# A change to a kernel

A Trainium2 kernel in Tile. Each change is traced through the code before it is run; then its result is given, and at the end why.

## The inputs

From the reference program:

~~~python
D_MODEL = 1024
BATCH = 1
SEQ = 512
DEPTH = 2
N_MIXERS = 2
GRID_W = 64
NA_HEADS = 16
NA_HEAD_DIM = D_MODEL // NA_HEADS
NA_WIN_ROWS = 8
NA_WIN_COLS = 16
FN_GROUPS = 8
FN_GROUP_DIM = D_MODEL // FN_GROUPS
D_FF = ((8 * D_MODEL // 3 + 127) // 128) * 128
CONV_W = 3
LN_EPS = 1e-5
ALPHA = (2.0 * DEPTH) ** 0.25
BETA = (8.0 * DEPTH) ** -0.25
N_NA_LAYERS = (DEPTH + 1) // 2
N_FN_LAYERS = DEPTH // 2
kernel_name = "hybrid_natten_fnet_convffn_deepnorm_adaln"
_drawn_inputs = setup_inputs
def setup_inputs(seed: int = 0) -> dict:
    key = jax.random.key(seed)
    ks = jax.random.split(key, 20)
    D, F = D_MODEL, D_FF
    nrm = lambda k, shape, s: jax.random.normal(k, shape, jnp.float32) * s
    x = nrm(ks[0], (BATCH, SEQ, D), 1.0)
    c = nrm(ks[1], (BATCH, D), 1.0)
    ada_w = nrm(ks[2], (DEPTH, D, 6 * D), 0.1 * D ** -0.5)
    ada_b = nrm(ks[3], (DEPTH, 6 * D), 0.01)
    w_qk = nrm(ks[4], (N_NA_LAYERS, D, 2 * D), D ** -0.5)
    w_v = nrm(ks[5], (N_NA_LAYERS, D, D), BETA * D ** -0.5)
    na_w_qkv = jnp.concatenate([w_qk, w_v], axis=-1)
    na_rpb = nrm(ks[6], (N_NA_LAYERS, NA_HEADS, 2 * NA_WIN_ROWS - 1, 2 * NA_WIN_COLS - 1), 0.02)
    na_w_o = nrm(ks[7], (N_NA_LAYERS, D, D), BETA * D ** -0.5)
    fn_w_o = nrm(ks[8], (N_FN_LAYERS, D, D), BETA * D ** -0.5)
    ln1_g = 1.0 + nrm(ks[9], (DEPTH, D), 0.01)
    ln1_b = nrm(ks[10], (DEPTH, D), 0.01)
    ffn_w_up = nrm(ks[11], (DEPTH, D, 2 * F), BETA * D ** -0.5)
    ffn_conv_w = nrm(ks[12], (DEPTH, CONV_W, F), CONV_W ** -0.5)
    ffn_conv_b = nrm(ks[13], (DEPTH, F), 0.01)
    ffn_w_down = nrm(ks[14], (DEPTH, F, D), BETA * F ** -0.5)
    ln2_g = 1.0 + nrm(ks[15], (DEPTH, D), 0.01)
    ln2_b = nrm(ks[16], (DEPTH, D), 0.01)
    return {"x": x, "c": c, "ada_w": ada_w, "ada_b": ada_b,
            "na_w_qkv": na_w_qkv, "na_rpb": na_rpb, "na_w_o": na_w_o, "fn_w_o": fn_w_o,
            "ln1_g": ln1_g, "ln1_b": ln1_b,
            "ffn_w_up": ffn_w_up, "ffn_conv_w": ffn_conv_w, "ffn_conv_b": ffn_conv_b, "ffn_w_down": ffn_w_down,
            "ln2_g": ln2_g, "ln2_b": ln2_b}
def setup_inputs(seed=0):
    import zlib
    import numpy as np
    out = dict(_drawn_inputs(seed))
    spreads = {}
    factors = {'ada_b': 8.0,
     'na_rpb': 64.0,
     'ln1_g': 41.861,
     'ln1_b': 43.613,
     'ffn_conv_b': 32.971,
     'ln2_g': 49.964,
     'ln2_b': 53.336}
    for name, (base, spread) in spreads.items():
        noise = np.random.default_rng([zlib.crc32(name.encode()), seed]).standard_normal(out[name].shape)
        drawn = base * np.exp(spread * noise) if base else spread * noise
        out[name] = __import__('jax').numpy.asarray(drawn.astype(out[name].dtype))
    for name, factor in factors.items():
        out[name] = (out[name] * factor).astype(out[name].dtype)
    return out
~~~

## The kernel

This version passes the check below. Parts that the changes do not touch are left out, as marked.

~~~python
import math
from contextlib import ExitStack
import concourse.bass as bass
import concourse.tile as tile
from concourse import mybir
from concourse.bass import AP
from concourse.masks import make_identity
from concourse._compat import with_exitstack
F32 = mybir.dt.float32
F32R = mybir.dt.float32r
AF = mybir.ActivationFunctionType
ALU = mybir.AluOpType
P = 128
D = 1024
KT = D // P
S = 512
ST = S // P
F = 2816
FT = F // P
HEADS = 16
PAIRS = HEADS // 2
HD = 64
GROUPS = 8
DEPTH = 2
ALPHA = (2.0 * DEPTH) ** 0.25
LN_EPS = 1e-5
GELU_C = 0.044715
RPB_W = 32
RPB_H = 15 * RPB_W
RPB_PAD = 32
NBIAS = 264
COL_C = 0
COL_ADAB = 8
COL_LNG = COL_ADAB + DEPTH * 6 * KT
COL_LNB = COL_LNG + DEPTH * 2 * KT
COL_CW = COL_LNB + DEPTH * 2 * KT
COL_CB = COL_CW + DEPTH * 3 * FT
NCOLS = COL_CB + DEPTH * FT
ROW_GATE = 0
ROW_LNG = 4
ROW_LNB = 8
@with_exitstack
def tile_hybrid_encoder(ctx: ExitStack, tc: tile.TileContext, xT, x, cols_d, rows_d, ada0, ada_w, wqk0, wqk, wv,
                        wo, fnwo, up, down, rpb, mask_d, cas_seq, cas_ch, out):
    nc = tc.nc
    V, A, G, T = nc.vector, nc.scalar, nc.gpsimd, nc.tensor
    const = ctx.enter_context(tc.tile_pool(name="const", bufs=1))
    big = ctx.enter_context(tc.tile_pool(name="big", bufs=31))
    wraw = ctx.enter_context(tc.tile_pool(name="wraw", bufs=4))
    wsp = ctx.enter_context(tc.tile_pool(name="wsp", bufs=4))
    tmp = ctx.enter_context(tc.tile_pool(name="tmp", bufs=5))
    sml = ctx.enter_context(tc.tile_pool(name="sml", bufs=6))
    psum = ctx.enter_context(tc.tile_pool(name="psum", bufs=8, space=bass.MemoryType.PSUM))
    def bigt(shape, dtype, name):
        return big.tile(shape, dtype, tag="big", name=name)
    def bank(name, aux=False):
        if aux:
            return psum.tile([P, 512], F32, tag="aux", name=name, bufs=2)
        return psum.tile([P, 512], F32, tag="bank", name=name, bufs=6)
    def after(ins):
        return tc.issue_after(ins.ins)
    def f32(ap):
        return ap.bitcast(F32)
    def mm(o, lhsT, rhs, start, stop):
        return T.matmul(o, lhsT=lhsT, rhs=rhs, start=start, stop=stop)
    def mm3(o, lh, ll, rh, rl, start, stop):
        mm(o, lh, rh, start, False)
        mm(o, lh, rl, False, False)
        return mm(o, ll, rh, False, stop)
    cols = const.tile([P, NCOLS], F32, name="cols")
    nc.sync.dma_start(out=cols, in_=cols_d)
    ident = const.tile([P, P], F32, name="ident")
    make_identity(nc, ident)
    ones_r = const.tile([P, P], F32R, name="ones_r")
    G.memset(f32(ones_r), 1.0)
    mhalf = const.tile([P, 1], F32, name="mhalf")
    G.memset(mhalf, -0.5)
    def adab(l, v):
        o = COL_ADAB + (l * 6 + v) * KT
        return cols[:, o : o + KT]
    def lncol(base, l, i):
        o = base + (l * 2 + i) * KT
        return cols[:, o : o + KT]
    cs = const.tile([P, KT], F32, name="cs")
    ccol = cols[:, COL_C : COL_C + KT]
    A.activation(out=cs, in_=ccol, func=AF.Exp, scale=-1.0)
    V.tensor_scalar(out=cs, in0=cs, scalar1=1.0, scalar2=None, op0=ALU.add)
    V.reciprocal(out=cs, in_=cs)
    V.tensor_tensor(out=cs, in0=cs, in1=ccol, op=ALU.mult)
    def ada_accumulate(l, v, result):
        acc = None
        for k in range(KT):
            raw = wraw.tile([P, D], F32, tag="raw", name=f"ada_{l}_{v}_{k}")
            nc.sync.dma_start(out=raw, in_=ada_w[l, k * P : (k + 1) * P, v * D : (v + 1) * D])
            if k == 0:
                acc = bigt([P, D], F32, f"acc_{l}_{v}")
                V.tensor_scalar(out=acc, in0=raw, scalar1=cs[:, 0:1], scalar2=None, op0=ALU.mult)
            else:
                V.scalar_tensor_tensor(out=acc, in0=raw, scalar=cs[:, k : k + 1], in1=acc, op0=ALU.mult,
                                       op1=ALU.add)
            if k == KT - 1:
                result[(l, v)] = acc
            yield
    def ada_row_sums(acc, name):
        res = []
        for h in range(2):
            a = acc[:, h * 512 : (h + 1) * 512]
            hi = tmp.tile([P, 512], F32R, tag="t", name=f"{name}_hi{h}")
            lo = tmp.tile([P, 512], F32R, tag="t", name=f"{name}_lo{h}")
            A.copy(out=hi, in_=a)
            V.tensor_tensor(out=lo, in0=a, in1=f32(hi), op=ALU.subtract)
            b = bank(f"{name}_{h}", aux=True)
            mm(b, ones_r, hi, True, False)
            mm(b, ones_r, lo, False, True)
            res.append(b)
        return res
    def ada_cols(accs, l, v, name):
        bs = ada_row_sums(accs[(l, v)], name)
        col = sml.tile([P, KT], F32, tag="adacol", name=f"{name}_col")
        for h in range(2):
            t = tmp.tile([P, 4, P], F32, tag="t", name=f"{name}_d{h}")
            V.tensor_tensor(out=t, in0=bs[h].rearrange("p (k q) -> p k q", q=P),
                            in1=ident.unsqueeze(1).to_broadcast([P, 4, P]), op=ALU.mult)
            V.tensor_reduce(out=col[:, 4 * h : 4 * h + 4], in_=t, axis=mybir.AxisListType.X, op=ALU.add)
        V.tensor_tensor(out=col, in0=col, in1=adab(l, v), op=ALU.add)
        return col
    def bcast_row(r, name):
        t = bigt([P, D], F32, name)
        nc.sync.dma_start(out=t, in_=rows_d[r : r + 1, :].to_broadcast([P, D]))
        return t
    def gate_row(accs, l, v, name):
        row = bcast_row(ROW_GATE + 2 * l + (0 if v == 2 else 1), f"{name}_row")
        bs = ada_row_sums(accs[(l, v)], name)
        for h in range(2):
            r = row[:, h * 512 : (h + 1) * 512]
            V.scalar_tensor_tensor(out=r, in0=bs[h], scalar=1.0, in1=r, op0=ALU.add, op1=ALU.add)
        return row
    def modulation(sh, sc, ln, name):
        m = const.tile([P, 2 * KT], F32, name=f"mod_{name}")
        sp, bp = m[:, :KT], m[:, KT:]
        V.tensor_scalar(out=sc, in0=sc, scalar1=1.0, scalar2=None, op0=ALU.add)
        V.tensor_tensor(out=sp, in0=sc, in1=lncol(COL_LNG, *ln), op=ALU.mult)
        V.tensor_tensor(out=bp, in0=sc, in1=lncol(COL_LNB, *ln), op=ALU.mult)
        V.tensor_tensor(out=bp, in0=bp, in1=sh, op=ALU.add)
        return m
    class Stream:
        def __init__(self):
            self.specs, self.raws, self.tiles, self.row = [], [], [], {}
        def add(self, src, shape, fold=None, tag="w", eng=None):
            self.specs.append((src, shape, fold, tag, eng or V))
            return len(self.specs) - 1
        def load(self, upto):
            while len(self.raws) <= min(upto, len(self.specs) - 1):
                i = len(self.raws)
                raw = wraw.tile(self.specs[i][1], F32, tag="raw", name=f"raw{i}")
                nc.sync.dma_start(out=raw, in_=self.specs[i][0])
                self.raws.append(raw)
        def emit(self, upto):
            while len(self.tiles) <= min(upto, len(self.specs) - 1):
                i = len(self.tiles)
                _, shape, fold, tag, eng = self.specs[i]
                self.load(i)
                raw = self.raws[i]
                if fold is not None:
                    G.tensor_tensor(out=raw, in0=raw, in1=self.row[fold], op=ALU.mult)
                if tag == "w":
                    hi = wsp.tile(shape, F32R, tag="hi", name=f"hi{i}")
                    lo = wsp.tile(shape, F32R, tag="lo", name=f"lo{i}")
                else:
                    hi = bigt(shape, F32R, f"hi{i}")
                    lo = bigt(shape, F32R, f"lo{i}")
                A.copy(out=hi, in_=raw)
                eng.tensor_tensor(out=lo, in0=raw, in1=f32(hi), op=ALU.subtract)
                self.tiles.append((hi, lo))
        def get(self, i):
            self.emit(i)
            t = self.tiles[i]
            return t
    W = Stream()
    AHEAD = 3
    X = [const.tile([P, D], F32, name=f"x{s}") for s in range(ST)]
    def statistics(s, banks):
        st = sml.tile([P, 2, 6], F32, tag="st", name="st")
        for h in range(2):
            xs = X[s][:, h * 512 : (h + 1) * 512]
            V.tensor_tensor(out=xs, in0=banks[h], in1=xs, op=ALU.add)
            V.bn_stats(out=st[:, h, :], in_=xs)
        mv = sml.tile([P, 2], F32, tag="mv", name="mv")
        V.bn_aggr(out=mv, in_=st)
        ve = sml.tile([P, 1], F32, tag="ve", name="ve")
        V.tensor_scalar(out=ve, in0=mv[:, 1:2], scalar1=LN_EPS, scalar2=None, op0=ALU.add)
        y = sml.tile([P, 1], F32, tag="y", name="y")
        power = G.tensor_tensor(out=y, in0=ve, in1=mhalf, op=ALU.pow)
        q = sml.tile([P, 1], F32, tag="q", name="q")
        V.tensor_scalar(out=q, in0=y, scalar1=y, scalar2=ve, op0=ALU.mult, op1=ALU.mult)
        V.tensor_scalar(out=q, in0=q, scalar1=-0.5, scalar2=1.5, op0=ALU.mult, op1=ALU.add)
        V.tensor_tensor(out=y, in0=y, in1=q, op=ALU.mult)
        return mv, y, power
    def normalise(s, banks):
        mv, y, power = statistics(s, banks)
        last = V.tensor_scalar(out=X[s], in0=X[s], scalar1=mv[:, 0:1], scalar2=y, op0=ALU.subtract, op1=ALU.mult)
        return power, last
    def alpha_rows(l, i, name):
        g = bcast_row(ROW_LNG + 2 * l + i, f"{name}_g")
        b = bcast_row(ROW_LNB + 2 * l + i, f"{name}_b")
        A.mul(g, g, ALPHA)
        A.mul(b, b, ALPHA)
        return g, b
    def residual(s, rows, eng=G):
        eng.tensor_tensor(out=X[s], in0=X[s], in1=rows[0], op=ALU.mult)
        eng.tensor_tensor(out=X[s], in0=X[s], in1=rows[1], op=ALU.add)
    def new_u(name):
        uh = [bigt([P, 2, S], F32R, f"{name}h{j}") for j in range(4)]
        ul = [bigt([P, 2, S], F32R, f"{name}l{j}") for j in range(4)]
        return uh, ul
    def transpose_tile(s, mod, u):
        uh, ul = u
        c = slice(s * P, (s + 1) * P)
        for h in range(2):
            b = bank("tr", aux=True)
            for j in range(4):
                k = 4 * h + j
                T.transpose(out=b[:, j * P : (j + 1) * P], in_=X[s][:, k * P : (k + 1) * P], identity=ident)
            t = tmp.tile([P, 4, P], F32, tag="t", name="ut")
            for j in range(4):
                k = 4 * h + j
                A.activation(out=t[:, j, :], in_=b[:, j * P : (j + 1) * P], func=AF.Identity,
                             scale=mod[:, k : k + 1], bias=mod[:, KT + k : KT + k + 1])
            for j2 in range(2):
                q = 2 * h + j2
                tv = t[:, 2 * j2 : 2 * j2 + 2, :]
                A.copy(out=uh[q][:, :, c], in_=tv)
                V.tensor_tensor(out=ul[q][:, :, c], in0=tv, in1=f32(uh[q][:, :, c]), op=ALU.subtract)
    iqk, iv0, iv1 = {}, [], []
    iqk0 = []
    for j in range(4):
        iqk0.append(W.add(wqk0[j], [P, 2, 384], eng=G))
        iv0.append(W.add(wv[0, j], [P, 2, 512], eng=G))
    iqk[1] = [None, W.add(wqk[PAIRS + 1], [P, KT, P], eng=G)]
    iv1 = [W.add(wv[1, j], [P, 2, 512]) for j in range(4)]
    for p in range(2, PAIRS):
        iqk[p] = [W.add(wqk[p], [P, KT, P], eng=G), W.add(wqk[PAIRS + p], [P, KT, P], eng=G)]
    iwo = [W.add(wo[k * P : (k + 1) * P, :], [P, D], fold=(0, 2), tag="w" if k < 4 else "big") for k in range(KT)]
    iup, idn = {}, {}
    LAST = 8
    iup[0] = [[W.add(up[0, f, j], [P, KT, P]) for j in range(2)] for f in range(FT)]
    idn[0] = [W.add(down[0, f * P : (f + 1) * P, :], [P, D], fold=(0, 5),
                    tag="big" if FT - LAST <= f < FT - LAST + 4 else "w") for f in range(FT)]
    ifn = [W.add(fnwo[k * P : (k + 1) * P, :], [P, D], fold=(1, 2), tag="w" if k < 4 else "big") for k in range(KT)]
    iup[1] = [[W.add(up[1, f, j], [P, KT, P]) for j in range(2)] for f in range(FT)]
    idn[1] = [W.add(down[1, f * P : (f + 1) * P, :], [P, D], fold=(1, 5),
                    tag="big" if FT - LAST <= f < FT - LAST + 4 else "w") for f in range(FT)]
    accs = {}
    u0 = new_u("u0")
    mod0 = const.tile([P, 2 * KT], F32, name="mod0")
    vb = [bank(f"v0_{kb}") for kb in range(4)]
    qb, kb_, qb1 = bank("q0"), bank("k0"), bank("q1", aux=True)
    xt = {}
    def load_chunk(k):
        raws = []
        n = 2 if k == 0 else 4
        for h in range(2):
            raw = bigt([P, 4, 256], F32, f"ada0_{k}_{h}")
            for i in range(0, 4, n):
                nc.sync.dma_start(out=raw[:, i : i + n, :], in_=ada0[k, :, 4 * h + i : 4 * h + i + n, :])
            raws.append(raw)
        if k % 2 == 0:
            xt[k // 2] = bigt([P, 2, S], F32, f"xt{k // 2}")
# ... lines 269 to 274 left out
        elif k % 2 == 0:
            W.load(iv0[k // 2])
        return raws
    accq, redq, done = {}, {}, {}
    def cond_first():
        acc, red = tmp.tile([P, 256], F32, tag="t", name="acc00"), bank("red", aux=True)
        for i in range(KT):
            r = raws[0][i // 4][:, i % 4, :]
            if i < 4:
                for b in range(2):
                    mm(red[:, b : b + 1], r[:, b * P : (b + 1) * P], cs[:, i : i + 1], i == 0 and b == 0, False)
            elif i == 4:
                V.tensor_scalar(out=acc, in0=r, scalar1=cs[:, i : i + 1], scalar2=None, op0=ALU.mult)
            else:
                V.scalar_tensor_tensor(out=acc, in0=r, scalar=cs[:, i : i + 1], in1=acc, op0=ALU.mult, op1=ALU.add)
        for b in range(2):
            mm(red[:, b : b + 1], acc[:, b * P : (b + 1) * P], f32(ones_r[:, 0:1]), False, b == 1)
        redq[0] = red
    def cond_accumulate(k):
        pair = tmp.tile([P, 2, 256], F32, tag="t", name="acc0")
        acc = [pair[:, j, :] for j in range(2)]
        for i in range(KT):
            r, o = raws[k][i // 4][:, i % 4, :], acc[i % 2]
            if i < 2:
                V.tensor_scalar(out=o, in0=r, scalar1=cs[:, i : i + 1], scalar2=None, op0=ALU.mult)
            else:
                V.scalar_tensor_tensor(out=o, in0=r, scalar=cs[:, i : i + 1], in1=o, op0=ALU.mult, op1=ALU.add)
        accq[k] = acc[0]
        return V.tensor_tensor(out=acc[0], in0=acc[0], in1=acc[1], op=ALU.add)
    def cond_reduce(k):
        acc, red = accq.pop(k), bank("red", aux=True)
        for b in range(2):
            mm(red[:, b : b + 1], acc[:, b * P : (b + 1) * P], f32(ones_r[:, 0:1]), True, True)
        redq[k] = red
    def cond_finish(k):
        red = redq.pop(k)
        V.tensor_tensor(out=mod0[:, KT + k : KT + k + 1], in0=red[:, 0:1], in1=adab(0, 0)[:, k : k + 1], op=ALU.add)
        done["mod"] = V.scalar_tensor_tensor(out=mod0[:, k : k + 1], in0=red[:, 1:2], scalar=1.0,
                                             in1=adab(0, 1)[:, k : k + 1], op0=ALU.add, op1=ALU.add)
        x_ = xt[k // 2][:, k % 2, :]
        uh, ul = u0[0][k // 2][:, k % 2, :], u0[1][k // 2][:, k % 2, :]
        scale, bias = mod0[:, k : k + 1], mod0[:, KT + k : KT + k + 1]
        if k == 0:
            t = tmp.tile([P, S], F32, tag="t", name="u00")
# ... lines 319 to 324 left out
        return V.tensor_tensor(out=ul, in0=x_, in1=f32(uh), op=ALU.subtract)
    def first_qk(k):
        uh, ul = u0[0][k // 2][:, k % 2, :], u0[1][k // 2][:, k % 2, :]
        wh, wl = (t[:, k % 2, :] for t in W.get(iqk0[k // 2]))
        for n, (w, u) in enumerate(((wh, uh), (wh, ul), (wl, uh))):
            for m, (b, step) in enumerate(((qb, -1), (kb_, 1), (qb1, -1))):
                mm(b, w[:, m * P : (m + 1) * P], u[:, ::step], k == 0 and n == 0, k == KT - 1 and n == 2)
    def first_v(k):
        uh, ul = u0[0][k // 2][:, k % 2, :], u0[1][k // 2][:, k % 2, :]
        vh, vl = W.get(iv0[k // 2])
        for n, (u, w) in enumerate(((uh, vh), (ul, vh), (uh, vl))):
            for kb in range(4):
                mm(vb[kb], u[:, kb * P : (kb + 1) * P], w[:, k % 2, :], k == 0 and n == 0, k == KT - 1 and n == 2)
    raws = [load_chunk(k) for k in range(3)]
# ... lines 339 to 360 left out
    PT = []
# ... lines 362 to 369 left out
    QK = {}
    ao = {}
    def evict_split(hi, lo, b, scale=None):
        if scale is None:
            done["act"] = A.copy(out=hi, in_=b)
            done["dve"] = V.tensor_tensor(out=lo, in0=b, in1=f32(hi), op=ALU.subtract)
        else:
            A.mul(hi, b, scale)
            V.scalar_tensor_tensor(out=lo, in0=b, scalar=scale, in1=f32(hi), op0=ALU.mult, op1=ALU.subtract)
    def evict_v(c, banks):
        for kb in range(4):
            t = bigt([P, 1024], F32R, f"v{c}_{kb}")
            t4 = t.rearrange("p (a b c) -> p a b c", b=4, c=64)
            evict_split(t4[:, :, 0:4:3, :], t4[:, :, 1:3, :], banks[kb].rearrange("p (a b c) -> p a b c", b=2, c=64))
            Vt[(c, kb)] = t
    def evict_qk(p, qbank, kbank):
        q = bigt([P, 2, S], F32R, f"q{p}")
        k = bigt([P, 2, S], F32R, f"k{p}")
        ends = qbank.rearrange("p (a c) -> p a c", c=64)[:, 0:8:7, :]
        q2 = q.rearrange("p t (a c) -> p t a c", c=64)
        evict_split(q[:, 0, 0:384], q[:, 1, 0:384], qbank[:, 64:448], HD ** -0.5)
        evict_split(q2[:, 0, 6:8, :], q2[:, 1, 6:8, :], ends, HD ** -0.5)
        evict_split(k[:, 0, :], k[:, 1, :], kbank)
        QK[p] = (q, k)
# ... lines 394 to 408 left out
    def proj_v1():
        banks = [bank(f"v1_{kb}") for kb in range(4)]
        for j in range(4):
            vh, vl = W.get(iv1[j])
            for i in range(2):
                uh, ul = u0[0][j][:, i, :], u0[1][j][:, i, :]
                k = 2 * j + i
                for kb in range(4):
                    c = slice(kb * P, (kb + 1) * P)
                    mm3(banks[kb], uh[:, c], ul[:, c], vh[:, i, :], vl[:, i, :], k == 0, k == KT - 1)
        evict_v(1, banks)
    def qcols(j):
        return lambda t, h, r: t[r, h, (3 - j) * P : (4 - j) * P]
    def kcols(j):
        if j == 0:
            return lambda t, h, r: t[r, h, :].rearrange("p (a c) -> p a c", c=P)[:, 0:4:3, :]
        return lambda t, h, r: t[r, h, (j - 1) * P : (j + 1) * P]
    def make_bias(head):
        bx = tmp.tile([P, NBIAS], F32, tag="bx", name=f"bx{head}", bufs=2)
# ... lines 428 to 431 left out
        bm = tmp.tile([P, 2, 256], F32, tag="t", name=f"bm{head}")
        G.tensor_tensor(out=bm[:, 1, :].rearrange("p (m k c) -> p m k c", m=4, c=8),
                        in0=bx[:, 0:256].rearrange("p (k m c) -> p m k c", m=4, c=8),
                        in1=mask[:, 1, :].rearrange("p (m k c) -> p m k c", m=4, c=8), op=ALU.add)
# ... lines 436 to 442 left out
    def scores(p):
        q, k = QK[p]
        heads = (2 * p, 2 * p + 1)
        rows = (slice(0, 64), slice(64, P))
        bm = [make_bias(h) for h in heads]
        pt = [bigt([P, 4, 256], F32, f"p{h}") for h in heads]
        mx, nmx, rs = ([sml.tile([P, 4], F32, tag=n, name=n) for _ in heads] for n in ("mx", "nmx", "rs"))
        for half in range(2):
            b = [bank(f"s{h}_{half}") for h in heads]
            for jj in range(2):
                j = 2 * half + jj
                qc, kc = qcols(j), kcols(j)
                for n, (x, y) in enumerate(((0, 0), (0, 1), (1, 0))):
                    for hh, r in enumerate(rows):
                        mm(b[hh][:, jj * 256 : (jj + 1) * 256], qc(q, x, r), kc(k, y, r), n == 0, n == 2)
            for hh in range(2):
                for jj in range(2):
                    j = 2 * half + jj
                    V.tensor_tensor_reduce(out=pt[hh][:, j, :], in0=b[hh][:, jj * 256 : (jj + 1) * 256],
                                           in1=bm[hh][:, min(j, 1), :], op0=ALU.add, op1=ALU.max, scale=1.0,
                                           scalar=-3.0e38, accum_out=mx[hh][:, j : j + 1])
        for hh in range(2):
            V.tensor_scalar(out=nmx[hh], in0=mx[hh], scalar1=-1.0, scalar2=None, op0=ALU.mult)
            for j in range(4):
                ex = A.activation(out=pt[hh][:, j, :], in_=pt[hh][:, j, :], func=AF.Exp, scale=1.0,
                                  bias=nmx[hh][:, j : j + 1], accum_out=rs[hh][:, j : j + 1])
            rec = V.reciprocal(out=rs[hh], in_=rs[hh])
            for j in range(4):
                norm = G.tensor_scalar(out=pt[hh][:, j, :], in0=pt[hh][:, j, :], scalar1=rs[hh][:, j : j + 1],
                                       scalar2=0.0, op0=ALU.mult, op1=ALU.add)
            probs[heads[hh]] = pt[hh]
        return ex, rec, norm
    OUT_AT = {0: 0, 1: 64, 2: 192, 3: 256}
    def transpose_probs(p):
        for hh in range(2):
            head = 2 * p + hh
            pt = probs.pop(head)
            ph, pl = PT[hh]
            b0, b1 = bank(f"pt{head}_0"), bank(f"pt{head}_1")
            for o, j, f, rows in ((b0[:, 64:192], 1, 0, slice(0, P)), (b0[:, 192:256], 0, 0, slice(64, P)),
                                  (b0[:, 256:384], 2, 0, slice(0, P)), (b0[:, 384:512], 1, 128, slice(0, P)),
                                  (b1[:, 0:128], 3, 0, slice(0, P)), (b1[:, 128:256], 2, 128, slice(0, P)),
                                  (b1[:, 256:320], 0, 128, slice(0, 64)), (b1[:, 320:448], 3, 128, slice(0, P))):
                T.transpose(out=o, in_=pt[rows, j, f : f + P], identity=ident[rows, rows])
            evict_split(ph[:, 64:512], pl[:, 64:512], b0[:, 64:512])
            evict_split(ph[:, 512:960], pl[:, 512:960], b1[:, 0:448])
    def weigh_values(p):
        t = bigt([P, 2, S], F32R, f"ao{p}")
        for hh in range(2):
            b = bank(f"av{p}_{hh}")
            h = (2 * p + hh) % 8
            for n, kb in enumerate((0, 3, 1, 2)):
                v = Vt[(p // 4, kb)][:, h * P : (h + 1) * P]
                o = OUT_AT[kb]
                for m, z in enumerate(PT[hh]):
                    mm(b[:, o : o + 256], v, z[:, kb * 256 : (kb + 1) * 256][:, ::-1], n == 0 and m == 0,
                       n == 3 and m == 1)
            r, r_lo = slice(64 * hh, 64 * hh + 64), slice(64 - 64 * hh, P - 64 * hh)
            bv = b.rearrange("p (h r c) -> p r h c", h=8, c=8)
            tv = t.rearrange("p t (r h c) -> p t r h c", h=8, c=8)
            d = tmp.tile([P, 8, 8, 8], F32, tag="t", name="avd")
            A.copy(out=tv[r, 0], in_=bv[r])
            V.tensor_tensor(out=d[r], in0=bv[r], in1=f32(tv[r, 0]), op=ALU.subtract)
            done["dve"] = V.tensor_tensor(out=tv[r, 1], in0=bv[r_lo], in1=d[r], op=ALU.add)
        ao[p] = t
    ada_list = [(0, 2), (0, 4), (0, 3), (0, 5), (1, 1), (1, 0), (1, 2), (1, 4), (1, 3), (1, 5)]
    def ada_iter():
        for l, v in ada_list:
            yield from ada_accumulate(l, v, accs)
    ada = ada_iter()
    def ada_step(n):
        for _ in range(n):
            next(ada, None)
    evict_qk(0, qb, kb_)
    evict_v(0, vb)
    ex, rec, norm = scores(0)
    W.emit(iv1[3])
    ADA = [12, 3, 3, 3, 3, 2, 0]
    with after(rec):
        ada_step(ADA[0])
    W.emit(iqk[2][1])
    for s in range(ST):
        nc.sync.dma_start(out=X[s], in_=x[s * P : (s + 1) * P, :])
    for i in range(PAIRS - 1):
        last_mm = proj_qk(i + 1)
        if i == 0:
            proj_v1()
        if i < 4:
            with after(norm):
                G.tensor_scalar(out=X[i], in0=X[i], scalar1=ALPHA, scalar2=0.0, op0=ALU.mult, op1=ALU.add)
        with after(last_mm):
            if i == 0:
                W.row[(0, 2)] = gate_row(accs, 0, 2, "g1_0")
            transpose_probs(i)
        if i + 2 == PAIRS:
            with after(done["act"]), after(done["dve"]):
                W.emit(iwo[3])
        ex, rec, norm = scores(i + 1)
        weigh_values(i)
        with after(ex), after(norm):
            if i + 3 < PAIRS:
                W.emit(iqk[i + 3][1])
        if i > 0:
            with after(done["dve"]):
                ada_step(ADA[i])
    ob = {}
    def wo_part(s, ks, st, sp):
        if st:
            ob[s] = [bank(f"wo{s}_{h}", aux=s == 0) for h in range(2)]
        c = slice(s * P, (s + 1) * P)
        for h in range(2):
            hs = slice(h * 512, (h + 1) * 512)
            for n, k in enumerate(ks):
                wh, wl = W.get(iwo[k])
                mm3(ob[s][h], ao[k][:, 0, c], ao[k][:, 1, c], wh[:, hs], wl[:, hs], st and n == 0,
                    sp and n == len(ks) - 1)
    def ffn(l, u, rows_in, finish, steps):
        uh, ul = u[0]
        hs = []
        def products(f, bs, half, js=(0, 1)):
            c = slice(0, S) if half is None else slice(256 * half, 256 * half + 256)
            for j in js:
                wh, wl = W.get(iup[l][f][j])
                for k in range(KT):
                    mm3(bs[j][:, c], wh[:, k, :], wl[:, k, :], uh[k // 2][:, k % 2, c], ul[k // 2][:, k % 2, c],
                        k == 0, k == KT - 1)
        def activate(f, bs):
            a, g = bs
            cw = [cols[:, COL_CW + (l * 3 + j) * FT + f :][:, 0:1] for j in range(3)]
            cb = cols[:, COL_CB + l * FT + f :][:, 0:1]
            t = tmp.tile([P, S], F32, tag="t", name="conv")
            A.activation(out=t, in_=a, func=AF.Identity, scale=cw[1], bias=cb)
            V.scalar_tensor_tensor(out=t[:, 1:], in0=a[:, : S - 1], scalar=cw[0], in1=t[:, 1:], op0=ALU.mult,
                                   op1=ALU.add)
            V.scalar_tensor_tensor(out=t[:, : S - 1], in0=a[:, 1:], scalar=cw[2], in1=t[:, : S - 1], op0=ALU.mult,
                                   op1=ALU.add)
            q = tmp.tile([P, S], F32, tag="t", name="gel")
            A.activation(out=q, in_=t, func=AF.Square)
            V.scalar_tensor_tensor(out=q, in0=q, scalar=1.0 / GELU_C, in1=t, op0=ALU.add, op1=ALU.mult)
            A.activation(out=q, in_=q, func=AF.Tanh, scale=GELU_C * math.sqrt(2.0 / math.pi))
            V.scalar_tensor_tensor(out=t, in0=q, scalar=1.0, in1=t, op0=ALU.add, op1=ALU.mult)
            V.scalar_tensor_tensor(out=t, in0=t, scalar=0.5, in1=g, op0=ALU.mult, op1=ALU.mult)
            h = bigt([P, 2, S], F32R, f"h{l}_{f}")
            A.copy(out=h[:, 0, :], in_=t)
            V.tensor_tensor(out=h[:, 1, :], in0=t, in1=f32(h[:, 0, :]), op=ALU.subtract)
            hs.append(h)
        mod = u[1]
        finish(0)
        finish(1)
        transpose_tile(0, mod, u[0])
        finish(2)
        transpose_tile(1, mod, u[0])
        power, last = finish(3)
        W.emit(iup[l][1][1])
        pre = [[bank(f"up{f}_{j}") for j in range(2)] for f in range(2)]
        products(0, pre[0], 0, (0, 1))
        transpose_tile(2, mod, u[0])
        products(1, pre[1], 0, (0,))
        transpose_tile(3, mod, u[0])
        products(1, pre[1], 0, (1,))
        for f in range(FT):
            if f < 2:
                bs = pre[f]
                products(f, bs, 1)
            else:
                bs = [bank(f"up{f}_{j}") for j in range(2)]
                products(f, bs, None)
            W.emit(iup[l][f][1] + AHEAD if f < FT - 2 else iup[l][FT - 1][1])
            if f < ST:
                with after(power):
                    residual(f, rows_in)
            with after(last):
                steps(f)
            activate(f, bs)
        return hs
    def down_proj(l, hs, order, steps, finish):
        bs = {s: [bank(f"dn{s}_{h}", aux=s == order[0]) for h in range(2)] for s in order}
        n0 = FT - LAST
        for f in range(n0):
            W.emit(idn[l][f] + AHEAD)
            wh, wl = W.get(idn[l][f])
            for s in order:
                c = slice(s * P, (s + 1) * P)
                for h in range(2):
                    cs_ = slice(h * 512, (h + 1) * 512)
                    mm3(bs[s][h], hs[f][:, 0, c], hs[f][:, 1, c], wh[:, cs_], wl[:, cs_], f == 0, False)
            steps(f)
        W.emit(idn[l][FT - 1])
        for s in order:
            c = slice(s * P, (s + 1) * P)
            for h in range(2):
                cs_ = slice(h * 512, (h + 1) * 512)
                for f in range(n0, FT):
                    wh, wl = W.get(idn[l][f])
                    mm3(bs[s][h], hs[f][:, 0, c], hs[f][:, 1, c], wh[:, cs_], wl[:, cs_], False, f == FT - 1)
            finish(s, bs[s])
    W.emit(iwo[5])
    wo_part(0, range(4), True, False)
    wo_part(1, range(4), True, False)
    transpose_probs(PAIRS - 1)
    wo_part(2, range(4), True, False)
    weigh_values(PAIRS - 1)
    with after(norm):
        W.emit(iwo[KT - 1])
    m1 = modulation(ada_cols(accs, 0, 3, "sh2_0"), ada_cols(accs, 0, 4, "sc2_0"), (0, 0), "ffn0")
    wo_part(3, range(4), True, False)
    W.emit(iup[0][0][1])
    rows = alpha_rows(0, 0, "ln1_0")
    def finish_wo(s):
        wo_part(s, range(4, KT), False, True)
        return normalise(s, ob[s])
    fst = {}
    def steps_up0(f):
        if f > 2:
            ada_step(2)
        if f == 14:
            W.row[(0, 5)] = gate_row(accs, 0, 5, "g2_0")
        if f == FT - 1:
            W.emit(idn[0][0] + 1)
            m = modulation(ada_cols(accs, 1, 0, "sh1_1"), ada_cols(accs, 1, 1, "sc1_1"), (0, 1), "fn")
            fst["mod"] = m
            fst["scale"] = const.tile([P, KT], F32, name="sp_f")
            V.tensor_scalar(out=fst["scale"], in0=m[:, :KT], scalar1=1.0 / S, scalar2=None, op0=ALU.mult)
    hs = ffn(0, (new_u("u1"), m1), rows, finish_wo, steps_up0)
    mod_f, sp_f = fst["mod"], fst["scale"]
    eo = {}
    def split_const(src, shape, name):
        raw = wraw.tile(shape, F32, tag="raw", name=f"{name}_raw")
        nc.sync.dma_start(out=raw, in_=src)
        hi = bigt(shape, F32R, f"{name}_h")
        lo = bigt(shape, F32R, f"{name}_l")
        A.copy(out=hi, in_=raw)
        V.tensor_tensor(out=lo, in0=raw, in1=f32(hi), op=ALU.subtract)
        return hi, lo
    def steps_dn0(f):
        ada_step(1)
        if f == 8:
            fst["seq"] = split_const(cas_seq, [P, 2, 2, 256], "cseq")
            fst["ch"] = split_const(cas_ch, [P, 2, P], "cch")
        if f == 10:
            fst["rows"] = alpha_rows(0, 1, "ln2_0")
    def butterfly(s, banks):
        normalise(s, banks)
        if s == 0:
            W.row[(1, 2)] = gate_row(accs, 1, 2, "g1_1")
        if s == 2:
            fst["m3"] = modulation(ada_cols(accs, 1, 3, "sh2_1"), ada_cols(accs, 1, 4, "sc2_1"), (1, 0), "ffn1")
        if s < 2:
            return
        t = s - 2
        for sign in range(2):
            eo[(sign, t)] = (bigt([P, D], F32R, f"eo{sign}{t}h"), bigt([P, D], F32R, f"eo{sign}{t}l"))
        for h in range(2):
            c = slice(h * 512, (h + 1) * 512)
            for sign, op in ((0, ALU.add), (1, ALU.subtract)):
                hi, lo = eo[(sign, t)]
                w = tmp.tile([P, 512], F32, tag="t", name="bf")
                eng = V if h == 0 else G
                ins = eng.tensor_tensor(out=w, in0=X[t][:, c], in1=X[t + 2][:, c], op=op)
                A.copy(out=hi[:, c], in_=w)
                V.tensor_tensor(out=lo[:, c], in0=w, in1=f32(hi[:, c]), op=ALU.subtract)
        fst["last"] = ins
    down_proj(0, hs, (0, 2, 1, 3), steps_dn0, butterfly)
    sq, ch = fst["seq"], fst["ch"]
    hb = {}
    def seq_part(g, t):
        if t == 0:
            hb[g] = bank(f"fs{g}", aux=g >= 6)
        for par in range(2):
            e = eo[(par, t)]
            c = slice(g * P, (g + 1) * P)
            mm3(hb[g][:, par * 256 : par * 256 + 256], e[0][:, c], e[1][:, c], sq[0][:, t, par, :], sq[1][:, t, par, :],
                t == 0 and par == 0, t == 1 and par == 1)
    yt = {}
    hq = {}
    def channel_input(g):
        hh = bigt([P, 514], F32R, f"fh{g}")
        hl = bigt([P, 514], F32R, f"fl{g}")
        b = hb.pop(g)
        sc = sp_f[:, g : g + 1]
        t0 = sml.tile([P, 1], F32, tag="t0", name="t0")
        V.tensor_scalar(out=t0, in0=b[:, 0:1], scalar1=sc, scalar2=mod_f[:, KT + g : KT + g + 1], op0=ALU.mult,
                        op1=ALU.add)
        src = b.rearrange("p (two k) -> p two k", two=2)
        halves = [AP(tensor=z.tensor, offset=z.offset, ap=[z.ap[0], [258, 2], [1, 256]]) for z in (hh, hl)]
        first = [AP(tensor=z.tensor, offset=z.offset, ap=[z.ap[0], [256, 2]]) for z in (hh, hl)]
        A.mul(halves[0], src, sc)
        V.scalar_tensor_tensor(out=halves[1], in0=src, scalar=sc, in1=f32(halves[0]), op0=ALU.mult, op1=ALU.subtract)
        ins = A.copy(out=first[0], in_=t0.to_broadcast([P, 2]))
        V.tensor_tensor(out=first[1], in0=t0.to_broadcast([P, 2]), in1=f32(first[0]), op=ALU.subtract)
        rev = [AP(tensor=z.tensor, offset=z.offset + 256, ap=[z.ap[0], [257, 2], [-1, 256]]) for z in (hh, hl)]
        hq[g] = halves, rev
        return ins
    def channel_part(g):
        fwd, rev = hq.pop(g)
        yb = bank(f"fy{g}")
        mm3(yb, ch[0][:, 0, :], ch[1][:, 0, :], fwd[0], fwd[1], True, False)
        mm3(yb, ch[0][:, 1, :], ch[1][:, 1, :], rev[0], rev[1], False, True)
        y = bigt([P, 2, S], F32R, f"y{g}")
        src = yb.rearrange("p (two i) -> p i two", two=2)
        evict_split(y[:, 0, :].rearrange("p (i two) -> p i two", two=2),
                    y[:, 1, :].rearrange("p (i two) -> p i two", two=2), src)
        yt[g] = y
    m3 = fst["m3"]
    for t in range(2):
        for g in range(GROUPS):
            seq_part(g, t)
    for g in range(4):
        ins = channel_input(g)
    for g in range(GROUPS):
        if g + 4 < GROUPS:
            ins = channel_input(g + 4)
        if g < 4:
            with after(fst["last"]), after(ins):
                W.emit(ifn[g])
        channel_part(g)
    with after(fst["last"]), after(done["dve"]):
        for s in range(ST):
            residual(s, fst["rows"], V if s == 0 else G)
    rows = alpha_rows(1, 0, "ln1_1")
    fb = {}
    def fn_part(s, ks, st, sp):
        if st:
            fb[s] = [bank(f"fo{s}_{h}", aux=s == 0) for h in range(2)]
        c = slice(s * P, (s + 1) * P)
        for h in range(2):
            hs = slice(h * 512, (h + 1) * 512)
            for n, k in enumerate(ks):
                wh, wl = W.get(ifn[k])
                mm3(fb[s][h], yt[k][:, 0, c], yt[k][:, 1, c], wh[:, hs], wl[:, hs], st and n == 0,
                    sp and n == len(ks) - 1)
    for s in range(ST):
        fn_part(s, range(4), True, False)
        if s == 1:
            W.emit(ifn[KT - 1])
    W.emit(iup[1][0][1])
    def finish_fn(s):
        fn_part(s, range(4, KT), False, True)
        return normalise(s, fb[s])
    def steps_up1(f):
        if f > 2:
            ada_step(1)
        if f == 14:
            W.row[(1, 5)] = gate_row(accs, 1, 5, "g2_1")
        if f == FT - 1:
            W.emit(idn[1][0] + 1)
    hs = ffn(1, (new_u("u3"), m3), rows, finish_fn, steps_up1)
    def steps_dn1(f):
        if f == 10:
            fst["og"] = bcast_row(ROW_LNG + 3, "og")
            fst["ob"] = bcast_row(ROW_LNB + 3, "ob")
    def finish_out(s, banks):
        mv, y, _ = statistics(s, banks)
        for h in range(2):
            c = slice(h * 512, (h + 1) * 512)
            V.scalar_tensor_tensor(out=X[s][:, c], in0=X[s][:, c], scalar=mv[:, 0:1], in1=fst["og"][:, c],
                                   op0=ALU.subtract, op1=ALU.mult)
        for h in range(2):
            c = slice(h * 512, (h + 1) * 512)
            V.scalar_tensor_tensor(out=X[s][:, c], in0=X[s][:, c], scalar=y, in1=fst["ob"][:, c], op0=ALU.mult,
                                   op1=ALU.add)
            nc.sync.dma_start(out=out[s * P : (s + 1) * P, c], in_=X[s][:, c])
    down_proj(1, hs, (0, 1, 2, 3), steps_dn1, finish_out)
def _layouts(inputs):
    import numpy as np
    f = {k: np.asarray(v) for k, v in inputs.items()}
    def colv(v):
        return np.ascontiguousarray(v.reshape(-1, P).T)
# ... lines 811 to 826 left out
    ab = f["ada_b"].reshape(DEPTH, 6, D)
    r["rows"] = np.ascontiguousarray(np.stack(
        [ab[l, v] for l in range(DEPTH) for v in (2, 5)]
        + [f[f"ln{i}_g"][l] for l in range(DEPTH) for i in (1, 2)]
# ... lines 831 to 839 left out
    r["wv"] = np.ascontiguousarray(wq[:, 2 * D :].reshape(4, 2, P, 2, 512).transpose(3, 0, 2, 1, 4))
    r["wo"] = f["na_w_o"][0]
    r["fnwo"] = f["fn_w_o"][0]
    r["up"] = np.ascontiguousarray(f["ffn_w_up"].reshape(DEPTH, KT, P, 2, FT, P).transpose(0, 4, 3, 2, 1, 5))
    r["down"] = f["ffn_w_down"]
    rp = np.zeros((RPB_PAD + HEADS * RPB_H + 2 * RPB_PAD,), f["na_rpb"].dtype)
    rp[RPB_PAD : RPB_PAD + HEADS * RPB_H].reshape(HEADS, 15, RPB_W)[:, :, :31] = f["na_rpb"][0]
# ... lines 847 to 849 left out
    fm, fc = np.arange(256) // 64, np.arange(256) % 8
    rel = (8 * fm + fc - 23)[None, :] + (8 * a + qc)[:, None]
    mask = np.zeros((P, 2, 256), np.float32)
    mask[:, 1, :] = np.where((rel >= -8) & (rel < 8), np.float32(0), neg)
    mask[:, 0, :] = np.where((np.arange(256) // P)[None, :] != a[:, None], np.float32(0), neg)
    r["mask"] = mask
    s = np.arange(256)
    kk = np.arange(256)
    def cas(num, den):
        t = 2.0 * np.pi * (num % den) / den
        return np.cos(t) + np.sin(t)
# ... lines 861 to 865 left out
_INS = ["xT", "x", "cols", "rows", "ada0", "ada_w", "wqk0", "wqk", "wv", "wo", "fnwo", "up", "down", "rpb", "mask",
        "cas_seq", "cas_ch"]
def kernel(**inputs):
# ... lines 869 to 874 left out
    for name in _INS:
        a = lay[name]
        arrays[f"in_{name}_dram"] = a
        args.append(nc.dram_tensor(f"in_{name}_dram", a.shape, mybir.dt.from_np(a.dtype), kind="ExternalInput").ap())
    o = nc.dram_tensor("out_0_dram", (S, D), F32, kind="ExternalOutput").ap()
# ... lines 880 to 884 left out
~~~

## The check

Each version is built for the chip and then run in the instruction-level simulator with its race detector on. The run must end, and the outputs must be finite and agree with the reference within bounds. A version can fail by a data race, a semaphore race, a deadlock, NaN or inf, wrong values, a read of memory that it has not written, or a refusal by the build. The simulator fills memory that was never written with NaN and refuses most reads of bytes that still belong to an earlier tile. Tile gives a tile its slot at its first write; tiles of one tag take their slots in the order in which the code first writes them, while other ready work may be reordered; a deadlock over slots is found when the kernel is built.

## Change 1, to the kernel above

~~~diff
--- before.py
+++ after.py
@@ -145,9 +145,9 @@
         return m
     class Stream:
         def __init__(self):
-            self.specs, self.raws, self.tiles, self.row = [], [], [], {}
-        def add(self, src, shape, fold=None, tag="w", eng=None):
-            self.specs.append((src, shape, fold, tag, eng or V))
+            self.specs, self.raws, self.tiles = [], [], []
+        def add(self, src, shape, tag="w", eng=None):
+            self.specs.append((src, shape, tag, eng or V))
             return len(self.specs) - 1
         def load(self, upto):
             while len(self.raws) <= min(upto, len(self.specs) - 1):
@@ -158,11 +158,9 @@
         def emit(self, upto):
             while len(self.tiles) <= min(upto, len(self.specs) - 1):
                 i = len(self.tiles)
-                _, shape, fold, tag, eng = self.specs[i]
+                _, shape, tag, eng = self.specs[i]
                 self.load(i)
                 raw = self.raws[i]
-                if fold is not None:
-                    G.tensor_tensor(out=raw, in0=raw, in1=self.row[fold], op=ALU.mult)
                 if tag == "w":
                     hi = wsp.tile(shape, F32R, tag="hi", name=f"hi{i}")
                     lo = wsp.tile(shape, F32R, tag="lo", name=f"lo{i}")
@@ -179,11 +177,14 @@
     W = Stream()
     AHEAD = 3
     X = [const.tile([P, D], F32, name=f"x{s}") for s in range(ST)]
-    def statistics(s, banks):
+    def statistics(s, banks, gate):
         st = sml.tile([P, 2, 6], F32, tag="st", name="st")
         for h in range(2):
-            xs = X[s][:, h * 512 : (h + 1) * 512]
-            V.tensor_tensor(out=xs, in0=banks[h], in1=xs, op=ALU.add)
+            c = slice(h * 512, (h + 1) * 512)
+            xs = X[s][:, c]
+            t = tmp.tile([P, 512], F32, tag="t", name="gy")
+            V.tensor_tensor(out=t, in0=banks[h], in1=gate[:, c], op=ALU.mult)
+            V.tensor_tensor(out=xs, in0=t, in1=xs, op=ALU.add)
             V.bn_stats(out=st[:, h, :], in_=xs)
         mv = sml.tile([P, 2], F32, tag="mv", name="mv")
         V.bn_aggr(out=mv, in_=st)
@@ -196,8 +197,8 @@
         V.tensor_scalar(out=q, in0=q, scalar1=-0.5, scalar2=1.5, op0=ALU.mult, op1=ALU.add)
         V.tensor_tensor(out=y, in0=y, in1=q, op=ALU.mult)
         return mv, y, power
-    def normalise(s, banks):
-        mv, y, power = statistics(s, banks)
+    def normalise(s, banks, gate):
+        mv, y, power = statistics(s, banks, gate)
         last = V.tensor_scalar(out=X[s], in0=X[s], scalar1=mv[:, 0:1], scalar2=y, op0=ALU.subtract, op1=ALU.mult)
         return power, last
     def alpha_rows(l, i, name):
@@ -206,9 +207,9 @@
         A.mul(g, g, ALPHA)
         A.mul(b, b, ALPHA)
         return g, b
-    def residual(s, rows, eng=G):
-        eng.tensor_tensor(out=X[s], in0=X[s], in1=rows[0], op=ALU.mult)
-        eng.tensor_tensor(out=X[s], in0=X[s], in1=rows[1], op=ALU.add)
+    def residual(s, rows):
+        V.tensor_tensor(out=X[s], in0=X[s], in1=rows[0], op=ALU.mult)
+        V.tensor_tensor(out=X[s], in0=X[s], in1=rows[1], op=ALU.add)
     def new_u(name):
         uh = [bigt([P, 2, S], F32R, f"{name}h{j}") for j in range(4)]
         ul = [bigt([P, 2, S], F32R, f"{name}l{j}") for j in range(4)]
@@ -230,7 +231,8 @@
                 q = 2 * h + j2
                 tv = t[:, 2 * j2 : 2 * j2 + 2, :]
                 A.copy(out=uh[q][:, :, c], in_=tv)
-                V.tensor_tensor(out=ul[q][:, :, c], in0=tv, in1=f32(uh[q][:, :, c]), op=ALU.subtract)
+                last = V.tensor_tensor(out=ul[q][:, :, c], in0=tv, in1=f32(uh[q][:, :, c]), op=ALU.subtract)
+        return last
     iqk, iv0, iv1 = {}, [], []
     iqk0 = []
     for j in range(4):
@@ -240,17 +242,17 @@
     iv1 = [W.add(wv[1, j], [P, 2, 512]) for j in range(4)]
     for p in range(2, PAIRS):
         iqk[p] = [W.add(wqk[p], [P, KT, P], eng=G), W.add(wqk[PAIRS + p], [P, KT, P], eng=G)]
-    iwo = [W.add(wo[k * P : (k + 1) * P, :], [P, D], fold=(0, 2), tag="w" if k < 4 else "big") for k in range(KT)]
+    iwo = [W.add(wo[k * P : (k + 1) * P, :], [P, D], tag="w" if k < 4 else "big") for k in range(KT)]
     iup, idn = {}, {}
     LAST = 8
     iup[0] = [[W.add(up[0, f, j], [P, KT, P]) for j in range(2)] for f in range(FT)]
-    idn[0] = [W.add(down[0, f * P : (f + 1) * P, :], [P, D], fold=(0, 5),
+    idn[0] = [W.add(down[0, f * P : (f + 1) * P, :], [P, D],
                     tag="big" if FT - LAST <= f < FT - LAST + 4 else "w") for f in range(FT)]
-    ifn = [W.add(fnwo[k * P : (k + 1) * P, :], [P, D], fold=(1, 2), tag="w" if k < 4 else "big") for k in range(KT)]
+    ifn = [W.add(fnwo[k * P : (k + 1) * P, :], [P, D], tag="w" if k < 4 else "big") for k in range(KT)]
     iup[1] = [[W.add(up[1, f, j], [P, KT, P]) for j in range(2)] for f in range(FT)]
-    idn[1] = [W.add(down[1, f * P : (f + 1) * P, :], [P, D], fold=(1, 5),
+    idn[1] = [W.add(down[1, f * P : (f + 1) * P, :], [P, D],
                     tag="big" if FT - LAST <= f < FT - LAST + 4 else "w") for f in range(FT)]
-    accs = {}
+    accs, gates = {}, {}
     u0 = new_u("u0")
     mod0 = const.tile([P, 2 * KT], F32, name="mod0")
     vb = [bank(f"v0_{kb}") for kb in range(4)]
@@ -517,7 +519,7 @@
     evict_v(0, vb)
     ex, rec, norm = scores(0)
     W.emit(iv1[3])
-    ADA = [12, 3, 3, 3, 3, 2, 0]
+    ADA = [10, 3, 3, 3, 3, 2, 0]
     with after(rec):
         ada_step(ADA[0])
     W.emit(iqk[2][1])
@@ -532,7 +534,7 @@
                 G.tensor_scalar(out=X[i], in0=X[i], scalar1=ALPHA, scalar2=0.0, op0=ALU.mult, op1=ALU.add)
         with after(last_mm):
             if i == 0:
-                W.row[(0, 2)] = gate_row(accs, 0, 2, "g1_0")
+                gates[(0, 2)] = gate_row(accs, 0, 2, "g1_0")
             transpose_probs(i)
         if i + 2 == PAIRS:
             with after(done["act"]), after(done["dve"]):
@@ -598,7 +600,7 @@
         products(0, pre[0], 0, (0, 1))
         transpose_tile(2, mod, u[0])
         products(1, pre[1], 0, (0,))
-        transpose_tile(3, mod, u[0])
+        split = transpose_tile(3, mod, u[0])
         products(1, pre[1], 0, (1,))
         for f in range(FT):
             if f < 2:
@@ -608,10 +610,10 @@
                 bs = [bank(f"up{f}_{j}") for j in range(2)]
                 products(f, bs, None)
             W.emit(iup[l][f][1] + AHEAD if f < FT - 2 else iup[l][FT - 1][1])
-            if f < ST:
-                with after(power):
-                    residual(f, rows_in)
-            with after(last):
+            if 2 <= f < 2 + ST:
+                with after(split):
+                    residual(f - 2, rows_in)
+            with after(split):
                 steps(f)
             activate(f, bs)
         return hs
@@ -650,16 +652,19 @@
     rows = alpha_rows(0, 0, "ln1_0")
     def finish_wo(s):
         wo_part(s, range(4, KT), False, True)
-        return normalise(s, ob[s])
+        return normalise(s, ob[s], gates[(0, 2)])
     fst = {}
     def steps_up0(f):
-        if f > 2:
+        if 2 < f < FT - 2:
             ada_step(2)
-        if f == 14:
-            W.row[(0, 5)] = gate_row(accs, 0, 5, "g2_0")
+        if f == 8:
+            gates[(0, 5)] = gate_row(accs, 0, 5, "g2_0")
+        if f == 12:
+            fst["sc"] = ada_cols(accs, 1, 1, "sc1_1")
         if f == FT - 1:
             W.emit(idn[0][0] + 1)
-            m = modulation(ada_cols(accs, 1, 0, "sh1_1"), ada_cols(accs, 1, 1, "sc1_1"), (0, 1), "fn")
+        if f == 16:
+            m = modulation(ada_cols(accs, 1, 0, "sh1_1"), fst["sc"], (0, 1), "fn")
             fst["mod"] = m
             fst["scale"] = const.tile([P, KT], F32, name="sp_f")
             V.tensor_scalar(out=fst["scale"], in0=m[:, :KT], scalar1=1.0 / S, scalar2=None, op0=ALU.mult)
@@ -675,18 +680,18 @@
         V.tensor_tensor(out=lo, in0=raw, in1=f32(hi), op=ALU.subtract)
         return hi, lo
     def steps_dn0(f):
-        ada_step(1)
+        ada_step(2 if f < 8 else 1)
+        if f == 3:
+            gates[(1, 2)] = gate_row(accs, 1, 2, "g1_1")
+        if f == 12:
+            fst["m3"] = modulation(ada_cols(accs, 1, 3, "sh2_1"), ada_cols(accs, 1, 4, "sc2_1"), (1, 0), "ffn1")
         if f == 8:
             fst["seq"] = split_const(cas_seq, [P, 2, 2, 256], "cseq")
             fst["ch"] = split_const(cas_ch, [P, 2, P], "cch")
         if f == 10:
             fst["rows"] = alpha_rows(0, 1, "ln2_0")
     def butterfly(s, banks):
-        normalise(s, banks)
-        if s == 0:
-            W.row[(1, 2)] = gate_row(accs, 1, 2, "g1_1")
-        if s == 2:
-            fst["m3"] = modulation(ada_cols(accs, 1, 3, "sh2_1"), ada_cols(accs, 1, 4, "sc2_1"), (1, 0), "ffn1")
+        normalise(s, banks, gates[(0, 5)])
         if s < 2:
             return
         t = s - 2
@@ -697,8 +702,7 @@
             for sign, op in ((0, ALU.add), (1, ALU.subtract)):
                 hi, lo = eo[(sign, t)]
                 w = tmp.tile([P, 512], F32, tag="t", name="bf")
-                eng = V if h == 0 else G
-                ins = eng.tensor_tensor(out=w, in0=X[t][:, c], in1=X[t + 2][:, c], op=op)
+                ins = V.tensor_tensor(out=w, in0=X[t][:, c], in1=X[t + 2][:, c], op=op)
                 A.copy(out=hi[:, c], in_=w)
                 V.tensor_tensor(out=lo[:, c], in0=w, in1=f32(hi[:, c]), op=ALU.subtract)
         fst["last"] = ins
@@ -758,7 +762,7 @@
         channel_part(g)
     with after(fst["last"]), after(done["dve"]):
         for s in range(ST):
-            residual(s, fst["rows"], V if s == 0 else G)
+            residual(s, fst["rows"])
     rows = alpha_rows(1, 0, "ln1_1")
     fb = {}
     def fn_part(s, ks, st, sp):
@@ -778,12 +782,12 @@
     W.emit(iup[1][0][1])
     def finish_fn(s):
         fn_part(s, range(4, KT), False, True)
-        return normalise(s, fb[s])
+        return normalise(s, fb[s], gates[(1, 2)])
     def steps_up1(f):
         if f > 2:
             ada_step(1)
         if f == 14:
-            W.row[(1, 5)] = gate_row(accs, 1, 5, "g2_1")
+            gates[(1, 5)] = gate_row(accs, 1, 5, "g2_1")
         if f == FT - 1:
             W.emit(idn[1][0] + 1)
     hs = ffn(1, (new_u("u3"), m3), rows, finish_fn, steps_up1)
@@ -792,7 +796,7 @@
             fst["og"] = bcast_row(ROW_LNG + 3, "og")
             fst["ob"] = bcast_row(ROW_LNB + 3, "ob")
     def finish_out(s, banks):
-        mv, y, _ = statistics(s, banks)
+        mv, y, _ = statistics(s, banks, gates[(1, 5)])
         for h in range(2):
             c = slice(h * 512, (h + 1) * 512)
             V.scalar_tensor_tensor(out=X[s][:, c], in0=X[s][:, c], scalar=mv[:, 0:1], in1=fst["og"][:, c],
~~~

### Trace

1. The diff, hunk by hunk.
 - `Stream`: the fold field, `self.row` and the GpSimd multiply on `raw` are removed.
 - `statistics`/`normalise`: take `gate`. Each half now writes a new `tmp` tile, tag "t", name "gy", from `banks[h]` and `gate[:, c]`, and then adds it into `X[s]`.
 - `residual`: VectorE only.
 - `transpose_tile`: returns its last VectorE subtract.
 - `W.add` calls: fold dropped. New dict `gates`.
 - `ADA[0]`: 12 becomes 10. `gates[(0, 2)]` replaces `W.row`.
 - `ffn`: residuals move to f = 2..5. Residuals and steps are issued after `split`.
 - `finish_wo`, `butterfly`, `finish_fn`, `finish_out`: pass gates.
 - `steps_up0`: gate at f=8, columns at f=12 and modulation at f=16.
 - `steps_dn0`: two ada steps while f<8, gate (1,2) at f=3, `m3` at f=12.
 - `butterfly` sums on VectorE only. The last `residual` loop loses its engine argument.

2. Does the arithmetic hold? Before, the row multiplied the columns of `wo`, `down` and `fnwo`. Now it multiplies the output columns after the contraction. Both give row[n] · Σ a·w[:, n]. The row holds 1 + gate + bias through `rows_d` and `scalar=1.0` in `gate_row`, unchanged. The values agree up to rounding.

3. Are the accumulators ready at each new read? Each (l, v) takes 8 steps and is stored at k=7.
 - Initial 10: (0,2) done at 8, so the gate at i=0 finds its key. The loop adds 3+3+3+3+2+0 = 14, total 24. `m1` needs (0,4) at 16 and (0,3) at 24, exactly met.
 - `steps_up0`, two per trip from f=3: at f=8, 24+12 = 36, and (0,5) needs 32. At f=12, 44, and (1,1) needs 40. At f=16, 52, and (1,0) needs 48. At f=19, 58.
 - `steps_dn0`: at f=3, 58+8 = 66, and (1,2) needs 56. At f=12, 58+16+5 = 79, and (1,3) needs 72. At f=13, 80, so (1,5) is complete.
 All keys exist, so no Python lookup fails.

4. Are the new operands legal? The gy multiply is VectorE with one PSUM input (`banks[h]`) and one SBUF input (`gate[:, c]`), F32 output in SBUF. The Trainium skill's PSUM page allows VectorE at most one tensor input from PSUM, and this has one. The add is SBUF with SBUF, all from partition 0. Legal.

5. Is X ordering in `ffn` sound? `residual(f - 2, ...)` for f=2..5 covers s=0..3, after `split`, the last VectorE instruction of `transpose_tile(3)`. The transposes and statistics read and write X earlier in the code, and Tile orders those accesses. `split` precedes every instruction placed after it. No cycle from these edges.

6. What does the new "gy" tile wait on? Pool `tmp` has `bufs=5` and tag "t" is shared with `ada_row_sums` (`hi`, `lo` for each half) and `ada_cols` (`d0`, `d1`). Tiles of this tag are first written in code order, so gy gets its slot only after all "t" tiles coded before it have theirs. The question is whether any of those waits on the bank that gy is to read.

7. The first use is `finish_wo(0)`. The code order before it is:
 - `wo_part(0, range(4), True, False)`, where `bank(f"wo{s}_{h}", aux=s == 0)` gives `ob[0]` both "aux" banks (`bufs=2`). Its first matmuls write them.
 - `wo_part(1..2)`, `transpose_probs(7)`, `weigh_values(7)`.
 - `m1 = modulation(ada_cols(accs, 0, 3, "sh2_0"), ada_cols(accs, 0, 4, "sc2_0"), ...)`.
 - `wo_part(3, ...)`, then `ffn` with `finish(0)`.
 `ada_row_sums` asks for `bank(f"{name}_{h}", aux=True)`. Both aux slots belong to `ob[0]` until every access to those banks is over. The last accesses are the bank reads in `statistics(0)`.

8. Run the tag "t" queue by hand at that point, all five slots free in the best case.
 - `sh2_0_hi0` slot 1, `sh2_0_lo0` slot 2: written by ScalarE and VectorE from `acc`, no bank needed.
 - `mm(b, ones_r, hi, True, False)` into `sh2_0_0` needs an aux slot: waits on `ob[0]`.
 - `sh2_0_hi1` slot 3, `sh2_0_lo1` slot 4: can be written. Their matmuls also wait on aux.
 - `sh2_0_d0` would take slot 5, but its writer is `V.tensor_tensor(out=t, in0=bs[h]...)`, which reads the bank that no matmul has filled.
 So slot 5 is free but next in line is `d0`, then `d1`, then the four `sc2_0` hi/lo tiles and their two d tiles, and only then gy.

9. Does the release of `ob[0]` come without gy? In the old `statistics` the read was `V.tensor_tensor(out=xs, in0=banks[h], in1=xs, op=ALU.add)`: destination X, no "t" slot. The remaining `wo_part(0, range(4, KT), ...)` matmuls and that read could run ahead of the blocked condition work, so the aux banks came free and `sh2_0` proceeded. Now the read is `V.tensor_tensor(out=t, in0=banks[h], in1=gate[:, c], op=ALU.mult)`, whose `t` is gy.
 The chain closes: gy waits for `sh2_0_d0` to be first written; `d0` waits for the `sh2_0` matmuls; they wait for the aux banks of `ob[0]`; those wait for the two gy multiplies of s=0.

10. Can reordering break the ring? Running PE work ahead finishes all matmuls of `ob[0]`, but the bank is still unread. gy cannot pass `d0` in its tag, and `sh2_0_0` cannot take a "bank" slot because its tag is "aux". Even if gy could take slot order by readiness, the stated order of first writes forbids it. No line offers another route. The left-out parts of `weigh_values` and `proj_qk` lie before this point and cannot free `ob[0]`.

11. Does the same shape recur? In `down_proj(0, ...)`, `aux=s == order[0]` gives `dn0_0` and `dn0_1` both aux banks until `finish(0)`. `steps_dn0(3)` now calls `gate_row(accs, 1, 2, ...)`, which needs aux. Its hi/lo tiles take four "t" slots, `sh2_1_hi0` at f=12 takes the fifth, and `sh2_1_lo0` then waits on them. gy of `butterfly(0)` stands behind. Before the change, `gate_row` came after `normalise(0)` and the `m3` columns after `normalise(2)`. This is a second ring.

12. Remaining places. Gate (0,5) at f=8 and the columns at f=12 and f=16 in `steps_up0` find aux free, as `ob[0]` and the transposes are over by then. The `finish_fn` path has no condition columns between `fn_part(0)` and `finish(0)`, so it closes.

13. Weighing: values, keys, operand rules and X order close. The ring of step 9 holds on every schedule and is met first; step 11 adds a second. A wait over slots that never ends is found when the kernel is built. The forecast is a deadlock.

Verdict before the run: it deadlocks (chance of passing: 4 in 100).

### Result

The version deadlocked.

~~~text
DeadlockException: Deadlock detected!
Tile sh2_0_0_2443 (needed by I-2444, InstMatmult from kernel.py::65) is waiting for a slot of tag 'aux' of pool 'psum' (bufs=2); all of that tag's slots are held by wo0_0_2294, wo0_1_2295.
Tile hi37_2990 (needed by I-2992, InstTensorCopy from kernel.py::170) is waiting for a slot of tag 'hi' of pool 'wsp' (bufs=4); all of that tag's slots are held by hi33_2516, hi34_2522, hi35_2774, hi36_2780.
Tile raw41_3136 (needed by I-3137, InstDMACopy from kernel.py::156) is waiting for a slot of tag 'raw' of pool 'wraw' (bufs=4); all of that tag's slots are held by raw37_2988, raw38_3055, raw39_3061, raw40_3130.
If the tiles on a line above must be live at the same time, raise bufs= for their tag or give some of them another tag.
  line 884, in kernel: with _tile.TileContext(nc) as tc:
~~~

## Trying a fix

Steps 8 and 9 found this ring: sh2_0_0 waits in tag 'aux', bufs=2, on wo0_0 and wo0_1, whose reader needs gy's "t" slot behind sh2_0_d0. Multiplying in the bank itself needs no "t" tile, and also opens step 11's ring at dn0_0 and dn0_1.

~~~diff
--- before.py
+++ after.py
@@ -183,7 +183,6 @@
             c = slice(h * 512, (h + 1) * 512)
             xs = X[s][:, c]
-            t = tmp.tile([P, 512], F32, tag="t", name="gy")
-            V.tensor_tensor(out=t, in0=banks[h], in1=gate[:, c], op=ALU.mult)
-            V.tensor_tensor(out=xs, in0=t, in1=xs, op=ALU.add)
+            V.tensor_tensor(out=banks[h], in0=banks[h], in1=gate[:, c], op=ALU.mult)
+            V.tensor_tensor(out=xs, in0=banks[h], in1=xs, op=ALU.add)
             V.bn_stats(out=st[:, h, :], in_=xs)
         mv = sml.tile([P, 2], F32, tag="mv", name="mv")
~~~

The aux banks are now released without a slot of tag "t", so sh2_0 and later g1_1 can proceed. Each multiply has one PSUM input and writes F32 after the group has stopped; no SBUF is added. The remaining risk is a hidden wait in "big": about 27 of 31 slots are counted before butterfly(0), while the end of steps_up0 needs the u1 tiles released after the last products. That order appears to close. Chance of passing: 85 in 100.

The patched version passed the check.

The pass confirms that the ring closed through gy's "t" slot, though the patched version was not run on a chip. One change, the multiply written back into `banks[h]` in place of the gy tile, cures both rings, with no order added. It gives up an early release: each bank stays held until the add into `X[s]`. `steps_dn0` needs no mending, though its condition sums must still wait for `finish(0)` to free the aux pair. The forecast's count of 27 slots recounts correctly; the run proves the order, not the count.

## Why change 1 failed

The rule is the check's own: tiles of one tag get their slots at first writes, in code order. A bank's last reader must therefore need no slot queued behind work that wants that same bank. The `ada_cols` calls stood before `finish(0)` in the first kernel too. What protected them was `V.tensor_tensor(out=xs, in0=banks[h], in1=xs, op=ALU.add)`, which read the bank straight into X and took no "t" slot.

On a chip. The build stops while the instructions are being ordered, so no program exists and nothing reaches a chip.

The trace in hindsight. The forecast was right, and steps 8 and 9 decided it.

Step 7 misorders the calls: "`wo_part(1..2)`, `transpose_probs(7)`". In the code `transpose_probs(PAIRS - 1)` stands between `wo_part(1, ...)` and `wo_part(2, ...)`; the ring is unaffected.

The counts of step 3 recount correctly (24, 36, 44, 52, 58, 66, 79, 80). Step 10 sets left-out lines aside without resting on them, but it is wrong to count `weigh_values` among them: that function is printed in full.

Step 11's second ring is not named by the failing run's message. The patched version keeps `gate_row` at f=3 and the columns at f=12, both before `finish(0)`, and it passed: `statistics` no longer takes a "t" slot, so that ring is absent too.

To carry over. When the last reader of a bank gains a scratch tile, list the tiles of that scratch tag coded earlier and check whether the first write of any of them waits for a slot that this same bank holds. Check also whether such tiles can fill the tag while their last uses wait for that slot, as the four hi/lo tiles of `gate_row` and `sh2_1_hi0` together do in step 11.
